# A change to a kernel

A Trainium2 kernel in Tile. Each change is traced through the code before it is run; then its result is given, and at the end why.

## The inputs

From the reference program:

~~~python
D_MODEL = 1024
BATCH = 1
SEQ = 1024
DEPTH = 2
HEAD_DIM = 64
D_MIX = D_MODEL
N_Q_HEADS = 8
N_KV_HEADS = 2
GQA_GROUP = N_Q_HEADS // N_KV_HEADS
ATTN_W = N_Q_HEADS * HEAD_DIM
KV_W = N_KV_HEADS * HEAD_DIM
N_SG_HEADS = 4
SG_W = N_SG_HEADS * HEAD_DIM
SG_CHUNK = 128
N_CONV_GROUPS = 4
CONV_W = N_CONV_GROUPS * HEAD_DIM
CONV_K = 3
D_FF = 2816
Q_BLOCK = 128
GRID_W = 64
ROPE_THETA = 10000.0
AXIS_DIM = HEAD_DIM // 2
EPS = 1e-6
PROJ_SPLITS = (ATTN_W, KV_W, KV_W, SG_W, SG_W, CONV_W, CONV_W, CONV_W)
PROJ_W = sum(PROJ_SPLITS)
kernel_name = "hybrid_parallel_heads_encoder"
_drawn_inputs = setup_inputs
def setup_inputs(seed: int = 0) -> dict:
    key = jax.random.key(seed)
    ks = jax.random.split(key, 16)
    f32 = jnp.float32
    nrm = lambda k, shape, s: jax.random.normal(k, shape, f32) * s
    res_scale = (2.0 * DEPTH) ** -0.5
    return {
        "x": jax.random.normal(ks[0], (BATCH, SEQ, D_MODEL), f32),
        "norm1_g": 1.0 + nrm(ks[1], (DEPTH, D_MODEL), 0.02),
        "w_in": nrm(ks[2], (DEPTH, D_MODEL, PROJ_W), D_MODEL ** -0.5),
        "q_norm_g": 1.0 + nrm(ks[3], (DEPTH, HEAD_DIM), 0.02),
        "k_norm_g": 1.0 + nrm(ks[4], (DEPTH, HEAD_DIM), 0.02),
        "sg_norm_g": 1.0 + nrm(ks[5], (DEPTH, SG_W), 0.02),
        "sg_w": nrm(ks[6], (DEPTH, N_SG_HEADS, SG_CHUNK, SG_CHUNK), 0.5 * SG_CHUNK ** -0.5),
        "sg_b": 1.0 + nrm(ks[7], (DEPTH, N_SG_HEADS, SG_CHUNK), 0.1),
        "conv_w": nrm(ks[8], (DEPTH, CONV_K, CONV_W), CONV_K ** -0.5),
        "w_out": nrm(ks[9], (DEPTH, D_MIX, D_MODEL), D_MIX ** -0.5 * res_scale),
        "norm2_g": 1.0 + nrm(ks[10], (DEPTH, D_MODEL), 0.02),
        "ffn_w_up": nrm(ks[11], (DEPTH, D_MODEL, 2 * D_FF), D_MODEL ** -0.5),
        "ffn_conv_w": nrm(ks[12], (DEPTH, CONV_K, 2 * D_FF), CONV_K ** -0.5),
        "ffn_w_down": nrm(ks[13], (DEPTH, D_FF, D_MODEL), D_FF ** -0.5 * res_scale),
    }
def setup_inputs(seed=0):
    import zlib
    import numpy as np
    out = dict(_drawn_inputs(seed))
    spreads = {}
    factors = {'norm1_g': 3.778,
     'q_norm_g': 32.478,
     'k_norm_g': 34.12,
     'sg_norm_g': 40.319,
     'norm2_g': 18.286,
     'sg_b': 4.008}
    for name, (base, spread) in spreads.items():
        noise = np.random.default_rng([zlib.crc32(name.encode()), seed]).standard_normal(out[name].shape)
        drawn = base * np.exp(spread * noise) if base else spread * noise
        out[name] = __import__('jax').numpy.asarray(drawn.astype(out[name].dtype))
    for name, factor in factors.items():
        out[name] = (out[name] * factor).astype(out[name].dtype)
    return out
~~~

## The kernel

This version passes the check below.

~~~python
from contextlib import ExitStack
import concourse.bass as bass
import concourse.tile as tile
from concourse import mybir
from concourse._compat import with_exitstack
from concourse.masks import make_identity
F32 = mybir.dt.float32
F32R = mybir.dt.float32r
AF = mybir.ActivationFunctionType
ALU = mybir.AluOpType
AX = mybir.AxisListType
P = 128
D = 1024
NT = 1024
NB = NT // P
KC = D // P
DFF = 2816
NFF = DFF // P
EPS = 1e-6
C_K, C_SU, C_CB, C_CC, C_CX = 512, 768, 1280, 1536, 1792
FILL = (4.0, 1.6, 2.0)
LAG = 1
NCHUNK = [3] * 7 + [1]
class Trunk:
    def __init__(self, ctx, tc, ins, out):
        self.tc, self.nc, self.out = tc, tc.nc, out
        self.i = ins
        nc = self.nc
        self.sb = ctx.enter_context(tc.tile_pool(name="sb", bufs=1))
        self.sm = ctx.enter_context(tc.tile_pool(name="sm", bufs=1))
        self.ps = ctx.enter_context(
            tc.tile_pool(name="ps", bufs=2, space=bass.MemoryType.PSUM)
        )
        self.n = 0
        self.ident = self.sm.tile([P, P], F32, tag="ident", name="ident")
        make_identity(nc, self.ident)
        self.identr = self.sm.tile([P, P], F32R, tag="identr", name="identr")
        nc.vector.tensor_copy(self.identr, self.ident)
        self.mhalf = self.sm.tile([P, 8], F32, tag="mhalf", name="mhalf")
        nc.gpsimd.memset(self.mhalf, -0.5)
        self.accn = 0
        self.splitn = 0
    def name(self, s):
        self.n += 1
        return f"{s}_{self.n}"
    def slot(self, tag, shape, dt=F32):
        return self.sb.tile([P] + list(shape), dt, tag=tag, name=self.name(tag))
    def S(self, tag, shape=(1024,), dt=F32):
        return self.slot(tag, shape, dt)
    def small(self, tag, shape, dt=F32, bufs=2):
        return self.sm.tile(list(shape), dt, tag=tag, bufs=bufs, name=self.name(tag))
    def big(self, dt=F32):
        return self.ps.tile([P, 1024], dt, tag="big", bufs=2, name=self.name("big"))
    def acc(self, kind=None, dt=F32):
        if kind is None:
            kind = ("pa", "po", "pa", "pf")[self.accn % 4]
            self.accn += 1
        return self.ps.tile(
            [P, 512], dt, tag=kind, bufs=2 if kind == "pa" else 1, name=self.name(kind)
        )
    def copy(self, eng, out, in_):
        nc = self.nc
        if eng == "a":
            nc.scalar.activation(out, in_, AF.Copy)
        elif eng == "v":
            nc.vector.tensor_copy(out, in_)
        else:
            nc.gpsimd.tensor_scalar(
                out=out, in0=in_, scalar1=1.0, scalar2=1.0, op0=ALU.mult, op1=ALU.mult
            )
    def split(self, h, l, src, eh, el):
        self.copy(eh, h, src)
        e = self.nc.vector if el == "v" else self.nc.gpsimd
        e.tensor_tensor(out=l, in0=src, in1=h.bitcast(F32), op=ALU.subtract)
    def rstd(self, ss, n, width=1):
        ms = self.small("ms", [P, width], bufs=4)
        self.nc.gpsimd.tensor_scalar(
            out=ms, in0=ss, scalar1=1.0 / n, scalar2=EPS, op0=ALU.mult, op1=ALU.add
        )
        r = self.small("rs", [P, width], bufs=4)
        self.nc.gpsimd.tensor_tensor(out=r, in0=ms, in1=self.mhalf[:, 0:width], op=ALU.pow)
        return r
    def mm3(self, out, lh, ll, rh, rl, start, stop):
        mm = self.nc.tensor.matmul
        mm(out, lh, rh, start=start, stop=False)
        mm(out, lh, rl, start=False, stop=False)
        mm(out, ll, rh, start=False, stop=stop)
    def wpiece(self, src, raw, h, l, eh="p", el="p"):
        sh = list(src.shape[1:])
        w = self.S(raw, sh)
        self.nc.sync.dma_start(w, src)
        th, tl = self.S(h, sh, F32R), self.S(l, sh, F32R)
        self.split(th, tl, w, eh, el)
        return th, tl
    def consts(self, L):
        nc, i = self.nc, self.i
        raw = self.S("W4", [2, P])
        nc.gpsimd.memset(raw, 0.0)
        fw = i["ffn_conv_w"][L]
        for k in range(2):
            nc.sync.dma_start(
                raw[44 * k : 44 * k + 44, 0, :], fw[k].rearrange("(m c) -> m c", c=P)
            )
        nc.sync.dma_start(raw[0:44, 1, :], fw[2].rearrange("(m c) -> m c", c=P))
        nc.sync.dma_start(
            raw[88:94, 0, :], i["conv_w"][L].rearrange("k (j c) -> (k j) c", c=P)
        )
        nc.sync.dma_start(raw[94:98, 0, :], i["sg_b"][L])
        pt = self.acc()
        for j in range(2):
            nc.tensor.transpose(pt[:, j * P : (j + 1) * P], raw[:, j, :], self.ident)
        cst = self.small("cst", [P, 172], bufs=1)
        nc.vector.tensor_copy(cst, pt[:, 0:172])
        self.cst = cst
        half = self.small("csth", [P, 3, 22], bufs=1)
        for k, o in enumerate((22, 66, 150)):
            nc.vector.tensor_scalar_mul(half[:, k, :], cst[:, o : o + 22], 0.5)
        self.csth = half
        gs = self.small("gs", [P, 384], bufs=1)
        nc.sync.dma_start(gs[:, 0:64], i["q_norm_g"][L].partition_broadcast(P))
        nc.sync.dma_start(gs[:, 64:128], i["k_norm_g"][L].partition_broadcast(P))
        nc.sync.dma_start(gs[:, 128:384], i["sg_norm_g"][L].partition_broadcast(P))
        self.gs = gs
    def fcw(self, m, k):
        if m >= NFF:
            return self.csth[:, k, m - NFF : m - NFF + 1]
        o = (0, 44, 128)[k] + m
        return self.cst[:, o : o + 1]
    def ropetabs(self):
        nc = self.nc
        cs = self.S("W4", [2, 8, 64])
        nc.sync.dma_start(cs[:, 0], self.i["cos_tab"].rearrange("(b p) c -> p b c", p=P))
        nc.sync.dma_start(cs[:, 1], self.i["sin_tab"].rearrange("(b p) c -> p b c", p=P))
        res = []
        for n, tag in ((0, "Z0"), (1, "Z1")):
            g = self.gs[:, n * 64 : n * 64 + 64]
            if n == 0:
                g2 = self.small("gq", [P, 64], bufs=1)
                nc.vector.tensor_scalar_mul(g2, g, 0.125)
                g = g2
            t = self.slot(tag, [2, 8, 64])
            nc.vector.tensor_tensor(
                out=t[:, 0], in0=cs[:, 0], in1=g.unsqueeze(1).to_broadcast([P, 8, 64]),
                op=ALU.mult,
            )
            gv = g.rearrange("p (x s f) -> p x s f", x=2, s=2)
            tv = t[:, 1].rearrange("p b (x s f) -> p b x s f", x=2, s=2)
            sv = cs[:, 1].rearrange("p b (x s f) -> p b x s f", x=2, s=2)
            for x in range(2):
                for s in range(2):
                    nc.vector.tensor_tensor(
                        out=tv[:, :, x, s, :],
                        in0=sv[:, :, x, s, :],
                        in1=gv[:, x, 1 - s, :].unsqueeze(1).to_broadcast([P, 8, 16]),
                        op=ALU.mult,
                    )
            res.append(t)
        self.qtab, self.ktab = res
    def load_g(self, g, tag):
        t = self.slot(tag, [D])
        self.nc.sync.dma_start(t, g.partition_broadcast(P))
        return t
    def alloc_hT(self):
        tags = [p[hl] for hl in range(2) for p in self.hreg]
        return [self.slot(t, [KC, 512], F32R) for t in tags]
    def norm_a(self, b, xt, g, tags):
        nc = self.nc
        xs = self.S(tags[b % 2])
        ss = self.small("ss", [P, 1], bufs=4)
        nc.scalar.activation(xs, xt, AF.Square, accum_out=ss)
        r = self.rstd(ss, D)
        nc.vector.scalar_tensor_tensor(
            out=xs, in0=xt, scalar=r, in1=g, op0=ALU.mult, op1=ALU.mult
        )
        return xs
    def norm_b(self, b, xs, hT):
        nc = self.nc
        pt = self.big()
        for k in range(KC):
            nc.tensor.transpose(
                pt[:, k * P : (k + 1) * P], xs[:, k * P : (k + 1) * P], self.ident
            )
        h, l = hT[b // 4], hT[2 + b // 4]
        s = slice((b % 4) * P, (b % 4 + 1) * P)
        pv = pt.rearrange("p (k t) -> p k t", k=KC)
        self.nc.scalar.activation(h[:, :, s], pv, AF.Copy)
        nc.vector.tensor_tensor(
            out=l[:, :, s], in0=pv, in1=h[:, :, s].bitcast(F32), op=ALU.subtract
        )
    def hblk(self, hT, b, k):
        s = slice((b % 4) * P, (b % 4 + 1) * P)
        return hT[b // 4][:, k, s], hT[2 + b // 4][:, k, s]
    def tok_mm(self, acc, hT, b, W, kper):
        for k in range(KC):
            lh, ll = self.hblk(hT, b, k)
            wh, wl = W[k // kper]
            self.mm3(acc, lh, ll, wh[:, k % kper, :], wl[:, k % kper, :], k == 0, k == KC - 1)
    def chan_mm_steps(self, acc, hT, half, W):
        wh, wl = W
        mm = self.nc.tensor.matmul
        for k in range(KC):
            h, l = hT[half][:, k, :], hT[2 + half][:, k, :]
            for j, (a, b) in enumerate(((wh, h), (wh, l), (wl, h))):
                mm(acc, a[:, k, :], b, start=k + j == 0, stop=k == KC - 1 and j == 2)
                if k < KC - 1 or j < 2:
                    yield
    def chan_mm(self, acc, hT, half, W):
        wh, wl = W
        for k in range(KC):
            self.mm3(
                acc, wh[:, k, :], wl[:, k, :], hT[half][:, k, :], hT[2 + half][:, k, :],
                k == 0, k == KC - 1,
            )
    def w_cols(self, L, c0, n):
        return self.i["w_in"][L][:, c0 : c0 + n].rearrange("(k p) c -> p k c", p=P)
    def load_wsv(self, L):
        v = self.w_cols(L, C_SU, 512)
        self.wsv = [
            self.wpiece(v[:, 2 * j : 2 * j + 2, :], f"E{8 + j % 2}", f"E{j}", f"E{4 + j}",
                        *(("a", "v") if L == 0 and j % 2 == 0 else ("p", "p")))
            for j in range(4)
        ]
    def susv(self, L, b, hT):
        nc = self.nc
        if b % 4 == 0:
            self.su[b // 4] = self.S(f"G{b // 4}", [4, 256])
            self.vnh[b // 4] = self.S(f"G{2 + b // 4}", [4, 256], F32R)
            self.vnl[b // 4] = self.S(f"G{4 + b // 4}", [4, 256], F32R)
        acc = self.acc()
        self.tok_mm(acc, hT, b, self.wsv, 2)
        nc.scalar.activation(self.su[b // 4][:, b % 4, :], acc[:, 0:256], AF.Copy)
        vn = self.S("W5", [256])
        ss = self.small("ssv", [P, 1], bufs=4)
        nc.scalar.activation(vn, acc[:, 256:512], AF.Square, accum_out=ss)
        r = self.rstd(ss, 256)
        nc.vector.scalar_tensor_tensor(
            out=vn, in0=acc[:, 256:512], scalar=r, in1=self.gs[:, 128:384],
            op0=ALU.mult, op1=ALU.mult,
        )
        self.split(self.vnh[b // 4][:, b % 4, :], self.vnl[b // 4][:, b % 4, :], vn, "p", "p")
    def load_sgw(self, L):
        nc = self.nc
        ws = self.S("W4", [4, P])
        nc.sync.dma_start(ws, self.i["sg_w"][L].rearrange("h p q -> p h q"))
        pt = self.acc()
        for h in range(4):
            nc.tensor.transpose(pt[:, h * P : (h + 1) * P], ws[:, h, :], self.ident)
        t = self.S("W2", [2, 4, P], F32R)
        pv = pt.rearrange("p (h q) -> p h q", h=4)
        nc.scalar.activation(t[:, 0], pv, AF.Copy)
        nc.vector.tensor_tensor(out=t[:, 1], in0=pv, in1=t[:, 0].bitcast(F32), op=ALU.subtract)
        self.wst = t
    def sg_half(self, half):
        nc = self.nc
        for h in range(4):
            acc = self.acc()
            av = acc[:, 0:256].rearrange("p (n c) -> p n c", c=64)
            cs = slice(h * 64, h * 64 + 64)
            self.mm3(
                av, self.wst[:, 0, h, :], self.wst[:, 1, h, :],
                self.vnh[half][:, :, cs], self.vnl[half][:, :, cs], True, True,
            )
            u = self.su[half][:, :, cs]
            nc.vector.scalar_tensor_tensor(
                out=u, in0=av, scalar=self.cst[:, 94 + h : 95 + h], in1=u,
                op0=ALU.add, op1=ALU.mult,
            )
        B = self.S(("E2", "W2")[half], [2, 512])
        for kc in range(2):
            acc = self.acc()
            for n in range(4):
                nc.tensor.transpose(
                    acc[:, n * P : (n + 1) * P],
                    self.su[half][:, n, kc * P : (kc + 1) * P], self.ident,
                )
            nc.scalar.activation(B[:, kc, :], acc, AF.Copy)
        self.mB[half] = B
    def conv3(self, t, u, w):
        nc = self.nc
        nc.scalar.activation(t, u, AF.Copy, scale=w[1])
        nc.vector.scalar_tensor_tensor(
            out=t[:, 1:NT], in0=u[:, 0 : NT - 1], scalar=w[0], in1=t[:, 1:NT],
            op0=ALU.mult, op1=ALU.add,
        )
        nc.vector.scalar_tensor_tensor(
            out=t[:, 0 : NT - 1], in0=u[:, 1:NT], scalar=w[2], in1=t[:, 0 : NT - 1],
            op0=ALU.mult, op1=ALU.add,
        )
    def cw_load(self, L, c0, n):
        return self.wpiece(
            self.w_cols(L, c0, P), "E5", ("G6", "G7")[n % 2], ("W0", "W3")[n % 2]
        )
    def conv_steps(self, L, hT):
        nc = self.nc
        order = [(j, c) for j in range(2) for c in (C_CC, C_CX, C_CB)]
        self.mC = [None, None]
        W = {0: self.cw_load(L, order[0][1], 0)}
        for n, (j, c) in enumerate(order):
            if n + 1 < len(order):
                j2, c2 = order[n + 1]
                W[n + 1] = self.cw_load(L, c2 + j2 * P, n + 1)
            if c == C_CC:
                cc = self.S("G1")
            elif c == C_CX:
                t = self.mC[j] = self.S(("Z0", "Z1")[j])
            for half in range(2):
                s = slice(half * 512, half * 512 + 512)
                pm = self.acc("pf")
                yield from self.chan_mm_steps(pm, hT, half, W[n])
                if c == C_CC:
                    nc.scalar.activation(cc[:, s], pm, AF.Copy)
                elif c == C_CX:
                    nc.vector.tensor_tensor(out=cc[:, s], in0=pm, in1=cc[:, s], op=ALU.mult)
                    if half == 1:
                        w = [self.cst[:, 88 + 2 * k + j : 89 + 2 * k + j] for k in range(3)]
                        self.conv3(t, cc, w)
                else:
                    nc.vector.tensor_tensor(out=t[:, s], in0=pm, in1=t[:, s], op=ALU.mult)
                yield
    def load_kvw(self, L):
        v = self.w_cols(L, C_K, 256)
        self.kvw = [
            self.wpiece(v[:, 4 * j : 4 * j + 4, :], ("E8", "E9")[j], ("G6", "G7")[j],
                        ("W0", "W3")[j], "a", "v")
            for j in range(2)
        ]
    def load_qw(self, L):
        v = self.w_cols(L, 0, 512)
        h, l = (self.slot(t, [KC, 512], F32R) for t in self.xreg)
        for j in range(4):
            raw = self.S(("E8", "E9")[j % 2], [2, 512])
            self.nc.sync.dma_start(raw, v[:, 2 * j : 2 * j + 2, :])
            s = slice(2 * j, 2 * j + 2)
            self.split(h[:, s], l[:, s], raw, "pa"[j % 2], "pv"[j % 2])
        self.qw = [(h, l)]
    def rope(self, dst, acc, nh, tab, b, tmp):
        nc = self.nc
        w = nh * 64
        a3 = acc[:, 0:w].rearrange("p (h c) -> p h c", c=64)
        t1 = tmp[:, 0, 0:w].rearrange("p (h c) -> p h c", c=64)
        t2 = tmp[:, 1, 0:w].rearrange("p (h c) -> p h c", c=64)
        nc.scalar.activation(t2, a3, AF.Square)
        ss = self.small("ssq", [P, 8], bufs=2)
        nc.vector.tensor_reduce(out=ss[:, 0:nh], in_=t2, op=ALU.add, axis=AX.X)
        r = self.rstd(ss[:, 0:nh], 64, nh)
        C = tab[:, 0, b, :].unsqueeze(1).to_broadcast([P, nh, 64])
        nc.vector.tensor_tensor(out=t1, in0=a3, in1=C, op=ALU.mult)
        a5 = acc[:, 0:w].rearrange("p (g s f) -> p g s f", s=2, f=16)
        t5 = tmp[:, 1, 0:w].rearrange("p (g s f) -> p g s f", s=2, f=16)
        S = tab[:, 1, b, :].rearrange("p (x s f) -> p x s f", s=2, f=16)
        for s in range(2):
            for x in range(2):
                nc.vector.tensor_tensor(
                    out=t5[:, x::2, s, :], in0=a5[:, x::2, 1 - s, :],
                    in1=S[:, x, s, :].unsqueeze(1).to_broadcast([P, nh, 16]), op=ALU.mult,
                )
        nc.gpsimd.tensor_tensor(out=t1, in0=t1, in1=t2, op=ALU.add)
        nc.gpsimd.tensor_tensor(
            out=dst.rearrange("p (h c) -> p h c", c=64), in0=t1,
            in1=r.unsqueeze(2).to_broadcast([P, nh, 64]), op=ALU.mult,
        )
    def kv_block(self, b, hT):
        nc = self.nc
        if b % 4 == 0:
            for g in range(2):
                self.kT[g][b // 4] = self.S(("E9", "W1", "W4", "W5")[2 * g + b // 4], [2, 512], F32R)
            self.V[b // 4] = self.S(("E3", "E4")[b // 4], [4, 2, 2, 64], F32R)
        acc = self.acc("pa")
        self.tok_mm(acc[:, 0:256], hT, b, self.kvw, 4)
        av = acc[:, 128:256].rearrange("p (g c) -> p g c", c=64)
        V = self.V[b // 4]
        nc.scalar.activation(V[:, b % 4, :, 0, :], av, AF.Copy)
        nc.vector.tensor_tensor(
            out=V[:, b % 4, :, 1, :], in0=av, in1=V[:, b % 4, :, 0, :].bitcast(F32),
            op=ALU.subtract,
        )
        kr = self.small("kr", [P, 128], bufs=2)
        if b == 0:
            self.ktmp = self.S("E5", [4, 2, 128])
        tmp = self.ktmp[:, b % 4]
        self.rope(kr, acc, 2, self.ktab, b, tmp)
        if b == 0:
            self.kcat = self.S("E0", [2, 2, 2, 2, 64], F32R)
        kc = self.kcat[:, b % 2]
        k3 = kr.rearrange("p (g c) -> p g c", c=64)
        kb = k3.unsqueeze(2).to_broadcast([P, 2, 2, 64])
        self.split(kc[:, :, 0], kc[:, :, 1], kb, "a", "v")
        pt = self.acc(("po", "pf")[b % 2], dt=F32R)
        kf = kc.rearrange("p g l d c -> p (g l) (d c)")
        for j in range(4):
            nc.tensor.transpose(pt[:, j * P : (j + 1) * P], kf[:, j, :], self.identr)
        for g in range(2):
            nc.scalar.activation(
                self.kT[g][b // 4][:, :, (b % 4) * P : (b % 4 + 1) * P],
                pt[:, g * 256 : g * 256 + 256].rearrange("p (l t) -> p l t", l=2), AF.Copy,
            )
    def q_block(self, b, hT):
        if b % 2 == 0:
            self.q[b // 2] = self.S(f"G{2 + b // 2}", [2, 512])
        acc = self.big()[:, 0:512]
        self.tok_mm(acc, hT, b, self.qw, 8)
        tmp = self.S(f"E{6 + b % 2}", [2, 512])
        self.rope(self.q[b // 2][:, b % 2, :], acc, 8, self.qtab, b, tmp)
    def q_transpose(self, b):
        nc = self.nc
        qc = self.S(self.ring(), [8, 2, 64], F32R)
        q3 = self.q[b // 2][:, b % 2, :].rearrange("p (h c) -> p h c", c=64)
        self.split(qc[:, :, 0, :], qc[:, :, 1, :], q3, "p", "p")
        pt = self.big(F32R)
        qf = qc.rearrange("p h l c -> p h (l c)")
        for h in range(8):
            nc.tensor.transpose(pt[:, h * P : (h + 1) * P], qf[:, h, :], self.identr)
        qT = self.S("G0", [8, P], F32R)
        nc.scalar.activation(qT.rearrange("p h t -> p (h t)"), pt, AF.Copy)
        self.qT = qT
    def ring(self):
        self.phn += 1
        return f"E{6 + self.phn % 3}"
    def att_scores(self, u, r, pu):
        nc = self.nc
        g = u % 2
        S = self.big()
        for half in range(2):
            o = S[:, half * 512 : half * 512 + 512]
            q = self.qT[:, 4 * g + r, :]
            nc.tensor.matmul(o, q, self.kT[g][half][:, 0, :], start=True, stop=False)
            nc.tensor.matmul(o, q, self.kT[g][half][:, 1, :], start=False, stop=True)
        nm = self.small("nm", [P, 1], bufs=4)
        nc.vector.tensor_reduce(out=nm, in_=S, op=ALU.max, axis=AX.X, negate=True)
        sm = self.small("sm", [P, 1], bufs=4)
        p = pu[:, r, :]
        nc.scalar.activation(p, S, AF.Exp, bias=nm, accum_out=sm)
        rv = self.small("rv", [P, 1], bufs=4)
        nc.vector.reciprocal(rv, sm)
        nc.gpsimd.tensor_scalar(
            out=p, in0=p, scalar1=rv, scalar2=1.0, op0=ALU.mult, op1=ALU.mult
        )
    def att_T(self, kc, pu):
        nc = self.nc
        pt = self.acc("pa")
        for r in range(4):
            nc.tensor.transpose(
                pt[:, r * P : (r + 1) * P], pu[:, r, kc * P : (kc + 1) * P], self.ident
            )
        hl = self.S(self.ring(), [2, 512], F32R)
        nc.scalar.activation(hl[:, 0, :], pt, AF.Copy)
        nc.vector.tensor_tensor(
            out=hl[:, 1, :], in0=pt, in1=hl[:, 0, :].bitcast(F32), op=ALU.subtract
        )
        return hl
    def att_PV(self, u, kc, O, hl):
        v = self.V[kc // 4][:, kc % 4, u % 2].rearrange("p l c -> p (l c)")
        self.nc.tensor.matmul(O, v, hl[:, 0, :], start=kc == 0, stop=False)
        self.nc.tensor.matmul(O, v, hl[:, 1, :], start=False, stop=kc == 7)
    def att_out(self, u, O):
        nc = self.nc
        b, g = u // 2, u % 2
        th = b // 4
        if b % 4 == 0:
            self.mA[th][g] = self.S((("E0", "E1"), ("G2", "G3"))[th][g], [2, 512])
        Ov = O.rearrange("p (j e t) -> p j e t", j=2, e=2)
        tmp = self.small("ot", [P, 2, P], bufs=2)
        s = slice((b % 4) * P, (b % 4 + 1) * P)
        A = self.mA[th][g]
        nc.scalar.activation(tmp[0:64], Ov[64:128, :, 0, :], AF.Copy)
        nc.scalar.activation(tmp[64:128], Ov[0:64, :, 1, :], AF.Copy)
        nc.vector.tensor_tensor(out=A[0:64, :, s], in0=Ov[0:64, :, 0, :], in1=tmp[0:64], op=ALU.add)
        nc.vector.tensor_tensor(
            out=A[64:128, :, s], in0=Ov[64:128, :, 1, :], in1=tmp[64:128], op=ALU.add
        )
    def attention(self, filler):
        NU = 2 * NB
        due = 0.0
        prev = None
        self.q_transpose(0)
        for u in range(NU + 1):
            if u < NU:
                pu = self.slot(self.xreg[u % 2], [4, 1024])
            if u > 0:
                O = self.acc("po")
                hls = []
            for kc in range(8):
                if u > 0:
                    hls.append(self.att_T(kc, prev))
                if u < NU and kc % 2 == 1:
                    self.att_scores(u, kc // 2, pu)
                if u % 2 == 1 and u < NU - 1 and kc == 7:
                    self.q_transpose(u // 2 + 1)
                due += FILL[0] if u == 0 else FILL[2] if u == NU else FILL[1]
                while due >= 1:
                    next(filler, None)
                    due -= 1
                if u > 0 and kc >= LAG:
                    self.att_PV(u - 1, kc - LAG, O, hls[kc - LAG])
            if u > 0:
                for kc in range(8 - LAG, 8):
                    self.att_PV(u - 1, kc, O, hls[kc])
                self.att_out(u - 1, O)
            prev = pu
    def load_wo0(self, L):
        h, l = (self.slot(t, [KC, 512], F32R) for t in self.xreg)
        v = self.i["w_out"][L][:, 0:512].rearrange("(k p) c -> p k c", p=P)
        for j in range(4):
            raw = self.S(("E5", "G1")[j % 2], [2, 512])
            self.nc.sync.dma_start(raw, v[:, 2 * j : 2 * j + 2, :])
            s = slice(2 * j, 2 * j + 2)
            self.split(h[:, s, :], l[:, s, :], raw, "a", "pv"[j % 2])
        self.wo0 = [(h, l)]
    def load_wo1(self, L):
        v = self.i["w_out"][L][:, 512:1024].rearrange("(k p) c -> p k c", p=P)
        raws = []
        for j in range(4):
            raw = self.S(("E5", "E8", "E3", "E4")[j], [2, 512])
            self.nc.sync.dma_start(raw, v[:, 2 * j : 2 * j + 2, :])
            raws.append(raw)
        self.wo1 = []
        for j in range(4):
            th = self.S(("E9", "W1", "W4", "W5")[j], [2, 512], F32R)
            tl = self.S(("G4", "G0", "E6", "E7")[j], [2, 512], F32R)
            self.split(th, tl, raws[j], "pa"[j % 2], "pv"[j % 2])
            self.wo1.append((th, tl))
    def out_proj(self, b, half):
        nc = self.nc
        th = b // 4
        s = slice((b % 4) * P, (b % 4 + 1) * P)
        t = slice(b * P, (b + 1) * P)
        n = b % 2
        mh = self.S(("G6", "G7")[n], [8, P], F32R)
        ml = self.S(("W0", "W3")[n], [8, P], F32R)
        srcs = [
            (slice(4, 6), self.mB[th][:, :, s]), (6, self.mC[0][:, t]), (7, self.mC[1][:, t]),
            (slice(0, 2), self.mA[th][0][:, :, s]), (slice(2, 4), self.mA[th][1][:, :, s]),
        ]
        for k, src in srcs:
            self.split(mh[:, k, :], ml[:, k, :], src, "a", "p")
        acc = self.acc()
        W, kper = (self.wo0, 8) if half == 0 else (self.wo1, 2)
        for n, k in enumerate([4, 5, 6, 7, 0, 1, 2, 3]):
            wh, wl = W[k // kper]
            self.mm3(
                acc, mh[:, k, :], ml[:, k, :], wh[:, k % kper, :], wl[:, k % kper, :], n == 0, n == 7
            )
        xv = self.x[b][:, half * 512 : half * 512 + 512]
        nc.vector.tensor_tensor(out=xv, in0=acc, in1=xv, op=ALU.add)
    def up_w(self, L, m):
        n = self.wun
        self.wun += 1
        v = self.i["ffn_w_up"][L][:, m * P : (m + 1) * P].rearrange("(k p) c -> p k c", p=P)
        o = 3 * ((n + 1) % 2)
        return self.wpiece(v, f"E{o}", f"E{o + 1}", f"E{o + 2}")
    def down_w(self, L, f):
        n = f % 3
        v = self.i["ffn_w_down"][L][f * P : (f + 1) * P, :]
        raw = self.S("Z0")
        self.nc.sync.dma_start(raw, v)
        th, tl = self.S(f"W{n}", (1024,), F32R), self.S(f"W{3 + n}", (1024,), F32R)
        self.split(th, tl, raw, "p", "p")
        return th, tl
    def up_tile(self, L, f, hT, W):
        nc = self.nc
        pg, pv = self.big(), self.big()
        for half in range(2):
            s = slice(half * 512, half * 512 + 512)
            self.chan_mm(pg[:, s], hT, half, W[0])
            self.chan_mm(pv[:, s], hT, half, W[1])
        tg = self.S(f"E{6 + f % 2}")
        self.conv3(tg, pg, [self.fcw(f, k) for k in range(3)])
        th = self.S("E8")
        nc.scalar.activation(th, tg, AF.Tanh, scale=0.5)
        nc.vector.scalar_tensor_tensor(
            out=tg, in0=th, scalar=1.0, in1=tg, op0=ALU.add, op1=ALU.mult
        )
        tv = self.S("E9")
        self.conv3(tv, pv, [self.fcw(NFF + f, k) for k in range(3)])
        nc.vector.tensor_tensor(out=tv, in0=tv, in1=tg, op=ALU.mult)
        n = f % 4
        gh, gl = self.S(f"G{2 * n}", (1024,), F32R), self.S(f"G{2 * n + 1}", (1024,), F32R)
        self.split(gh, gl, tv, "a", "v")
        return gh, gl
    def down(self, L, chunk, gs, W, b, last):
        nc = self.nc
        for half in range(2):
            acc = self.acc()
            s = slice(half * 512, half * 512 + 512)
            t = slice(b * P, (b + 1) * P)
            for n, f in enumerate(chunk):
                gh, gl = gs[f]
                wh, wl = W[f]
                self.mm3(acc, gh[:, t], gl[:, t], wh[:, s], wl[:, s], n == 0, n == len(chunk) - 1)
            xv = self.x[b][:, s]
            nc.vector.tensor_tensor(out=xv, in0=acc, in1=xv, op=ALU.add)
    def alloc_x(self):
        t = [self.slot(tag, [4, D]) for tag in self.xreg]
        self.x = [t[b // 4][:, b % 4, :] for b in range(NB)]
    def load_x(self, b, src):
        self.nc.sync.dma_start(self.x[b], src[b])
    def run(self, depth):
        nc, i = self.nc, self.i
        xin = i["x"][0].rearrange("(b p) d -> b p d", p=P)
        xout = self.out[0].rearrange("(b p) d -> b p d", p=P)
        self.xreg, self.hreg = ("H0", "H1"), [("H2", "H3"), ("H4", "H5")]
        for L in range(depth):
            if L == 0:
                self.alloc_x()
            hT = self.alloc_hT()
            self.su, self.vnh, self.vnl = [0, 0], [0, 0], [0, 0]
            self.mB, self.mA = [0, 0], [[0, 0], [0, 0]]
            self.kT, self.V, self.q = [[0, 0], [0, 0]], [0, 0], [0] * 4
            self.phn = self.wun = 0
            if L > 0:
                g1 = self.load_g(i["norm1_g"][L], "W1")
                self.load_wsv(L)
                self.consts(L)
            xs = [None] * NB
            for b in range(NB + 2):
                if b < NB:
                    if L == 0:
                        self.load_x(b, xin)
                        if b == 0:
                            g1 = self.load_g(i["norm1_g"][L], "W1")
                            self.load_wsv(L)
                            self.consts(L)
                    xs[b] = self.norm_a(b, self.x[b], g1, ("Z0", "Z1"))
                if 0 <= b - 1 < NB:
                    self.norm_b(b - 1, xs[b - 1], hT)
                if 0 <= b - 2 < NB:
                    self.susv(L, b - 2, hT)
            self.load_kvw(L)
            self.load_sgw(L)
            self.load_qw(L)
            self.ropetabs()
            if L > 0:
                for b in range(NB):
                    nc.sync.dma_start(xout[b], self.x[b])
            self.sg_half(0)
            for b in range(NB):
                self.kv_block(b, hT)
                if b == 2:
                    self.sg_half(1)
                self.q_block(b, hT)
            filler = self.conv_steps(L, hT)
            with self.tc.manual_schedule(engines={mybir.EngineType.PE}):
                self.attention(filler)
                for _ in filler:
                    pass
            self.load_wo0(L)
            self.xreg, self.hreg = self.hreg[1], [self.hreg[0], self.xreg]
            self.alloc_x()
            for b in range(NB):
                self.load_x(b, xin if L == 0 else xout)
            self.load_wo1(L)
            for b in range(NB):
                self.out_proj(b, 0)
            g2 = self.load_g(i["norm2_g"][L], "E8")
            hT = self.alloc_hT()
            for b in range(NB + 2):
                if b < NB:
                    self.out_proj(b, 1)
                if 0 <= b - 1 < NB:
                    xs[b - 1] = self.norm_a(b - 1, self.x[b - 1], g2, ("G1", "G5"))
                if 0 <= b - 2 < NB:
                    self.norm_b(b - 2, xs[b - 2], hT)
            f0 = 0
            gs, W = {}, {}
            pend = None
            for c in NCHUNK:
                chunk = list(range(f0, f0 + c))
                for f in chunk:
                    w = (self.up_w(L, f), self.up_w(L, NFF + f))
                    gs[f] = self.up_tile(L, f, hT, w)
                    if pend is not None:
                        for b in range(NB):
                            self.down(L, pend, gs, W, b, False)
                        pend = None
                    W[f] = self.down_w(L, f)
                f0 += c
                pend = chunk
            for b in range(NB):
                self.down(L, pend, gs, W, b, True)
                if L == depth - 1:
                    nc.sync.dma_start(xout[b], self.x[b])
@with_exitstack
def trunk(ctx: ExitStack, tc: tile.TileContext, ins, out, depth):
    Trunk(ctx, tc, ins, out).run(depth)
_INS = [
    "x", "norm1_g", "w_in", "q_norm_g", "k_norm_g", "sg_norm_g", "sg_w", "sg_b", "conv_w",
    "w_out", "norm2_g", "ffn_w_up", "ffn_conv_w", "ffn_w_down",
]
_OUTS = [((1, 1024, 1024), "float32")]
def _rope_tables():
    import numpy as np
    f = np.float32
    inv = (f(1.0) / np.power(f(10000.0), np.arange(16, dtype=f) * f(2) / f(32))).astype(f)
    t = np.arange(NT)
    cos, sin = [], []
    for pos in (t // 64, t % 64):
        a = (pos.astype(f)[:, None] * inv[None, :]).astype(np.float64)
        c, s = np.cos(a).astype(f), np.sin(a).astype(f)
        cos += [c, c]
        sin += [-s, s]
    return np.concatenate(cos, 1), np.concatenate(sin, 1)
def kernel(**inputs):
    import numpy as _np
    import concourse.bacc as _bacc
    import concourse.tile as _tile
    from concourse import mybir as _mybir
    from concourse.bass_utils import run_bass_kernel_spmd as _run
    nc = _bacc.Bacc("TRN2", target_bir_lowering=False, num_devices=1)
    arrays, aps = {}, {}
    data = {n: _np.ascontiguousarray(inputs[n]) for n in _INS}
    data["cos_tab"], data["sin_tab"] = _rope_tables()
    for name, a in data.items():
        arrays[f"in_{name}_dram"] = a
        aps[name] = nc.dram_tensor(
            f"in_{name}_dram", a.shape, _mybir.dt.from_np(a.dtype), kind="ExternalInput"
        ).ap()
    out = nc.dram_tensor(
        "out_0_dram", _OUTS[0][0], _mybir.dt.from_np(_np.dtype(_OUTS[0][1])), kind="ExternalOutput"
    ).ap()
    with _tile.TileContext(nc, schedule_with_timeline_sim=True) as tc:
        trunk(tc, aps, out, inputs["w_in"].shape[0])
    r = _run(nc, [arrays], core_ids=[0])
    return r.results[0]["out_0_dram"]
~~~

## The check

Each version is built for the chip and then run in the instruction-level simulator with its race detector on. The run must end, and the outputs must be finite and agree with the reference within bounds. A version can fail by a data race, a semaphore race, a deadlock, NaN or inf, wrong values, a read of memory that it has not written, or a refusal by the build. The simulator fills memory that was never written with NaN and refuses most reads of bytes that still belong to an earlier tile. Tile gives a tile its slot at its first write; tiles of one tag take their slots in the order in which the code first writes them, while other ready work may be reordered; a deadlock over slots is found when the kernel is built.

## Change 1, to the kernel above

~~~diff
--- before.py
+++ after.py
@@ -19,7 +19,9 @@
 EPS = 1e-6
 C_K, C_SU, C_CB, C_CC, C_CX = 512, 768, 1280, 1536, 1792
 FILL = (4.0, 1.6, 2.0)
-LAG = 1
+LAG = 2
+SLOTS = (0, 1, 3, 4)
+QSLOT = 5
 NCHUNK = [3] * 7 + [1]
 class Trunk:
     def __init__(self, ctx, tc, ins, out):
@@ -354,7 +356,7 @@
                     out=t5[:, x::2, s, :], in0=a5[:, x::2, 1 - s, :],
                     in1=S[:, x, s, :].unsqueeze(1).to_broadcast([P, nh, 16]), op=ALU.mult,
                 )
-        nc.gpsimd.tensor_tensor(out=t1, in0=t1, in1=t2, op=ALU.add)
+        nc.vector.tensor_tensor(out=t1, in0=t1, in1=t2, op=ALU.add)
         nc.gpsimd.tensor_tensor(
             out=dst.rearrange("p (h c) -> p h c", c=64), in0=t1,
             in1=r.unsqueeze(2).to_broadcast([P, nh, 64]), op=ALU.mult,
@@ -405,7 +407,7 @@
         nc = self.nc
         qc = self.S(self.ring(), [8, 2, 64], F32R)
         q3 = self.q[b // 2][:, b % 2, :].rearrange("p (h c) -> p h c", c=64)
-        self.split(qc[:, :, 0, :], qc[:, :, 1, :], q3, "p", "p")
+        self.split(qc[:, :, 0, :], qc[:, :, 1, :], q3, "a", "v")
         pt = self.big(F32R)
         qf = qc.rearrange("p h l c -> p h (l c)")
         for h in range(8):
@@ -482,9 +484,9 @@
             for kc in range(8):
                 if u > 0:
                     hls.append(self.att_T(kc, prev))
-                if u < NU and kc % 2 == 1:
-                    self.att_scores(u, kc // 2, pu)
-                if u % 2 == 1 and u < NU - 1 and kc == 7:
+                if u < NU and kc in SLOTS:
+                    self.att_scores(u, SLOTS.index(kc), pu)
+                if u % 2 == 1 and u < NU - 1 and kc == QSLOT:
                     self.q_transpose(u // 2 + 1)
                 due += FILL[0] if u == 0 else FILL[2] if u == NU else FILL[1]
                 while due >= 1:
~~~

### Trace

1. Hunks in order.
 - Constants: `LAG` goes 1 to 2, and `SLOTS = (0, 1, 3, 4)` and `QSLOT = 5` are new.
 - `rope`: the add `t1 + t2` moves from gpsimd to vector. It touches SBUF `tmp` tiles (tags E5, E6, E7).
 - `q_transpose`: the split of `q3` into `qc` (a ring tag) goes from "p","p" to "a","v".
 - `attention`: the scores move from kc 1,3,5,7 to kc 0,1,3,4. `q_transpose` moves from kc 7 to kc 5. Through `LAG`, `att_PV` runs two steps behind. The buffers are ring tags E6, E7, E8, PSUM tags big, pa and po, `qT` (G0) and `pu` (H tags).

2. The rope add. `t1` is written on vector from `a3` and the table. `t2` shares bytes with `t5`, whose four multiplies are also on vector. Both inputs are [P, nh*64] SBUF views starting at partition 0, so they start in the same quadrant. The last reader is the gpsimd multiply by `r`. Same-engine read-after-write on VectorE needs a semaphore, and Tile derives it from tile accesses. This closes.

3. The split on "a","v". `nc.scalar.activation(out, in_, AF.Copy)` writes `qc[:, :, 0, :]`, an F32R SBUF view of shape [P,8,64]. Vector then subtracts `h.bitcast(F32)` from `q3` into the l part. `kv_block` uses the same pair of engines and dtypes for `kc`. `q3` was written by gpsimd in `rope`, and the dependency on that tile is tracked. All operands are in SBUF and legal.

4. Scores order. `SLOTS.index(kc)` gives r = 0,1,2,3 at kc = 0,1,3,4, so all four rows of `pu` are written in each u < 16. The next unit's `att_T(0, prev)` reads `pu[:, 0..3, 0:128]`, after all four. Does writing `pu` at kc=0 clobber something still needed? `pu` of unit u takes `self.xreg[u % 2]`, from u=2 on last held by unit u-2's `pu`. That tile's last readers are the `att_T` calls of unit u-1, all earlier in the code. In unit u, `prev` sits in the other H tag. No clash.

5. `qT` at G0. `q_transpose(u//2+1)` runs at kc=5 of odd u, after the scores at kc=4 that read `self.qT[:, 4 * g + r, :]` for the old block. The even unit that follows reads the new `qT`. For u=1 it loads block 1, used by u=2,3; for u=13, block 7; u=15 is excluded by `u < NU - 1`. The G0 slot is freed by score matmuls issued before it. The data is right, provided the transposes can run.

6. Tail of PV. With LAG 2 the inner loop issues PV(0) at kc=2 through PV(5) at kc=7, and `range(8 - LAG, 8)` issues 6 and 7. Start is at kc 0 and stop at kc 7, so the accumulation group in tag po is complete.

7. The ring. `ring()` returns `f"E{6 + self.phn % 3}"`: three tags with bufs=1, so three slots. Counting from `self.phn = 0`:
 - `q_transpose(0)`: phn 1, E7.
 - u=0: no `att_T` and no `q_transpose`.
 - u=1: `att_T(0)` E8 (2), `att_T(1)` E6 (3), `att_T(2)` E7 (4), `att_T(3)` E8 (5), `att_T(4)` E6 (6), `att_T(5)` E7 (7).
 - u=1, kc=5: `q_transpose(1)` takes phn 8, E8.
 E8 was last given to `hls[3]`.

8. Do plain `att_T` steps fit in three slots at LAG 2? `att_T(3)` reuses the slot of `hls[0]`, read by PV(0), which the code issues at kc=2. `att_T(4)` needs PV(1), issued at kc=3. Each reuse waits on a PV already issued to PE, so the plain chain closes with no slack.

9. Does the extra ring tile fit? At kc=5 of u=1 the code issues, in order:
 - `hls.append(self.att_T(5, prev))`: four PE transposes into pa.
 - no scores, since 5 is not in SLOTS.
 - `self.q_transpose(1)`: `qc` on E8, then eight PE transposes of `qf` into big.
 - filler matmuls.
 - `self.att_PV(u - 1, kc - LAG, O, hls[kc - LAG])`: PV(3), which reads `hls[3]` on E8.
 The first write of `qc`, the scalar copy, can have E8 only after every accessor of `hls[3]` is done, PV(3)'s two matmuls included. The eight transposes need `qc`. They precede PV(3) in the PE code order.

10. Is PE order fixed there? The call is wrapped in `with self.tc.manual_schedule(engines={mybir.EngineType.PE}):`. Its body is not printed. The name, with PE as its only engine, and the hand-placed fillers through `FILL` indicate that PE instructions keep the written order. Then PE stands at the `qf` transposes waiting for `qc`, `qc` waits for E8's release, and the release waits for PV(3) behind those transposes. That is a closed cycle. It involves no timing, and the first trip through odd u meets it.

11. Could another path release E8? `hls[3]` has as readers only PV(3), plus the subtract within `att_T(3)`. PV(3) is issued nowhere earlier: kc=3 issues PV(1) and kc=4 issues PV(2). Other E8 users (`load_qw` raws, `load_wsv`) precede. Bufs stays 1 on pool `sb`. The cycle stands.

12. Comparison with the earlier placement, by count. LAG 1 with kc=7 gave `qc` the slot of `hls[5]`, whose PV(5) was issued at kc=6, before the transposes. Both the larger LAG and the extra ring tile are therefore needed for the fault. After `qc`, `att_T(6)` takes E6 from `hls[4]`, and PV(4) is issued at kc=6 after it. Only the ACT/DVE writes of `hl` wait there, while PE's transposes into pa do not need the slot. That place alone would not block.

13. PSUM. Big has two buffers and is taken by scores and by `qT`'s staging; pa has two, po one, pf one, which is eight banks in all as before. Filler uses pf only. No new bank demand appears.

14. Weighing. Engine moves and score slots close. The ring reuse at u=1, kc=5 is certain wherever PE keeps code order: `qc` on E8 needs PV(3), and PV(3) sits behind the transposes of `qc`. Slot allocation happens at build time, so the forecast is a slot deadlock found when the kernel is built, before any value is computed. The remaining doubt is whether the unprinted manual schedule lets PE reorder.

Verdict before the run: it deadlocks (chance of passing: 4 in 100).

### Result

The version deadlocked.

~~~text
DeadlockException: Deadlock detected!
Tile H4_872_4097 (needed by I-4099, InstDMACopy from kernel.py::598) is waiting for a slot of tag 'H4' of pool 'sb' (bufs=1); all of that tag's slots are held by H4_4_76.
Tile H5_873_4098 (needed by I-4103, InstDMACopy from kernel.py::598) is waiting for a slot of tag 'H5' of pool 'sb' (bufs=1); all of that tag's slots are held by H5_6_78.
Tile E3_876_4111 (needed by I-4112, InstDMACopy from kernel.py::516) is waiting for a slot of tag 'E3' of pool 'sb' (bufs=1); all of that tag's slots are held by E3_139_671.
Tile E4_877_4113 (needed by I-4114, InstDMACopy from kernel.py::516) is waiting for a slot of tag 'E4' of pool 'sb' (bufs=1); all of that tag's slots are held by E4_197_1075.
Tile E5_473_2375 (needed by I-2376, InstDMACopy from kernel.py::93) is waiting for a slot of tag 'E5' of pool 'sb' (bufs=1); all of that tag's slots are held by E5_328_1772.
Tile G6_329_1774 (needed by I-1776, InstTensorScalarPtr from kernel.py::70) is waiting for a slot of tag 'G6' of pool 'sb' (bufs=1); all of that tag's slots are held by G6_253_1473.
Tile E8_303_1667 (needed by I-1668, InstActivation from kernel.py::66) is waiting for a slot of tag 'E8' of pool 'sb' (bufs=1); all of that tag's slots are held by E8_290_1616.
If the tiles on a line above must be live at the same time, raise bufs= for their tag or give some of them another tag.
  line 722, in kernel: with _tile.TileContext(nc, schedule_with_timeline_sim=True) as tc:
~~~

## Trying a fix

Steps 9 and 10 found it. E8_303_1667, wanted by the InstActivation at line 66, is `qc` of `q_transpose(1)`. Its holder E8_290_1616 is `hls[3]`. PE must get PV(3) before the transposes of `qc`; moving the call behind `att_PV` keeps LAG 2 and QSLOT 5.

~~~diff
--- before.py
+++ after.py
@@ -487,6 +487,4 @@
                 if u < NU and kc in SLOTS:
                     self.att_scores(u, SLOTS.index(kc), pu)
-                if u % 2 == 1 and u < NU - 1 and kc == QSLOT:
-                    self.q_transpose(u // 2 + 1)
                 due += FILL[0] if u == 0 else FILL[2] if u == NU else FILL[1]
                 while due >= 1:
@@ -495,4 +493,6 @@
                 if u > 0 and kc >= LAG:
                     self.att_PV(u - 1, kc - LAG, O, hls[kc - LAG])
+                if u % 2 == 1 and u < NU - 1 and kc == QSLOT:
+                    self.q_transpose(u // 2 + 1)
             if u > 0:
                 for kc in range(8 - LAG, 8):
~~~

At kc=5 PV(3) now precedes the `qf` transposes, so E8 can be released. Then `att_T(6)` takes E6 from `hls[4]` and `att_T(7)` takes E7 from `hls[5]`. PV(4) and PV(5) follow only transposes into pa, whose two buffers suffice: the buffer for kc=7 was last used at kc=5. The next unit starts on E8, free after `qc`. `qT` still changes after the last score at kc=4. No space is added; a hidden second cycle is the remaining risk. Chance of passing: 93 in 100.

The patched version passed the check.

The run confirms that PV(3) ahead of the `qf` transposes ends the deadlock; the patched version was not run on a chip. The forecast's "follow only transposes into pa" is false: filler matmuls into pf, and before PV(4) the transposes into big, also intervene. The patch cures the fault and keeps every line of the change's intent, giving up only the place of `q_transpose` before the kc=5 filler and PV(3).

## Why change 1 failed

The deciding rule: an instruction on an engine with fixed order must not need a ring tile whose slot is released only by a later instruction of that engine. It comes from the code's order, with the build's message.

Before the change `LAG = 1` protected these lines. The slot that `qc` took belonged to a tile whose PV had been issued one trip earlier, ahead of the transposes. In the patched version the PV of the same trip comes first.

On a chip. The build stops while the instructions are being ordered, so no program exists and nothing reaches a chip.

The trace in hindsight. Step 9 decided it, on the count of step 7. Step 12 recounts correctly: under LAG 1 at kc=7 `qc` is phn 10, the slot of `hls[5]`, and PV(5) was issued at kc=6.

Step 10 rested on the unprinted body of `manual_schedule`, and step 14 kept that doubt. The deadlock, and the pass once the call only moved behind `att_PV`, both bear out the fixed PE order for this build. The plain chain of step 8 also holds up, since the patched version keeps that chain and LAG 2. Step 11 is too broad where it says that the other E8 users precede: `load_wo1`, the `load_g` of `norm2_g` and `up_tile` take E8 later in the code. None of them reads `hls[3]`, so none can release its slot, and the cycle stands.

To carry over. When a lag, a draw from a ring or the place of a draw changes under a fixed engine order, count every draw from the ring, including those of other helpers. Check that every use of the old tile on that engine is issued before any instruction of that engine that needs the new tile.
